# A change to a kernel

A Trainium2 kernel in raw Bass. Each change is traced through the code before it is run; then its result is given, and at the end why.

## The inputs

From the reference program:

~~~python
D_MODEL = 1024
BATCH = 1
SEQ = 512
DEPTH = 1
DEC_BATCH = 1
DEC_SEQ = 32
PAST_LEN = 256
CHUNK = 64
SSM_EXPAND = 2
D_INNER = SSM_EXPAND * D_MODEL
SSM_HEAD_DIM = 64
SSM_HEADS = D_INNER // SSM_HEAD_DIM
SSM_GROUPS = 8
SSM_HPG = SSM_HEADS // SSM_GROUPS
D_STATE = 128
SSM_CONV = 4
CONV_DIM = D_INNER + 2 * SSM_GROUPS * D_STATE
HEAD_DIM = 64
N_HEADS = D_MODEL // HEAD_DIM
N_KV_HEADS = 4
Q_PER_KV = N_HEADS // N_KV_HEADS
WINDOW = 128
PREV_CHUNKS = WINDOW // CHUNK
ROT_DIM = HEAD_DIM // 4
ROPE_THETA = 500000.0
D_FF = ((8 * D_MODEL // 3 + 255) // 256) * 256
FFN_CONV = 3
NORM_EPS = 1e-6
_IN_WIDTHS = (D_INNER, CONV_DIM, SSM_HEADS, N_HEADS * HEAD_DIM, N_KV_HEADS * HEAD_DIM, N_KV_HEADS * HEAD_DIM, 2 * D_MODEL)
IN_SPLITS = tuple(sum(_IN_WIDTHS[:i + 1]) for i in range(len(_IN_WIDTHS) - 1))
IN_WIDTH = sum(_IN_WIDTHS)
kernel_name = 'hybrid_ssd_swa_sink_convffn_stream_step'
~~~

The reference program's inputs, by name, type and shape:

~~~text
x_prompt: float32 [1, 512, 1024]
x_sample: float32 [1, 32, 1024]
cache_k: float32 [1, 1, 128, 4, 64]
cache_v: float32 [1, 1, 128, 4, 64]
state_ssm: float32 [1, 1, 32, 64, 128]
state_conv: float32 [1, 1, 3, 4096]
state_ffn_conv: float32 [1, 1, 2, 2816]
c_prompt: float32 [1, 1024]
c_sample: float32 [1, 1024]
w_ada: float32 [1, 1024, 6144]
b_ada: float32 [1, 6144]
norm_mix_pre: float32 [1, 1024]
norm_mix_post: float32 [1, 1024]
w_in: float32 [1, 1024, 9760]
ssm_conv_w: float32 [1, 4, 4096]
ssm_conv_b: float32 [1, 4096]
ssm_dt_bias: float32 [1, 32]
ssm_a_log: float32 [1, 32]
ssm_d: float32 [1, 32]
ssm_norm: float32 [1, 2048]
attn_sinks: float32 [1, 16]
w_ssm_out: float32 [1, 2048, 1024]
w_att_out: float32 [1, 1024, 1024]
w_out: float32 [1, 1024, 1024]
norm_ffn_pre: float32 [1, 1024]
norm_ffn_post: float32 [1, 1024]
w_ffn_in: float32 [1, 1024, 5632]
ffn_conv_w: float32 [1, 3, 2816]
ffn_conv_b: float32 [1, 2816]
w_ffn_out: float32 [1, 2816, 1024]
~~~

## The kernel

This version passes the check below. Parts that the changes do not touch are left out, as marked.

~~~python
from contextlib import ExitStack
import concourse.bass as bass
import numpy as np
from concourse import mybir
F32 = mybir.dt.float32
F32R = mybir.dt.float32r
ALU = mybir.AluOpType
ACT = mybir.ActivationFunctionType
AX = mybir.AxisListType
P = 128
D = 1024
KB = D // P
T, S = 512, 32
# ... lines 14 to 18 left out
GROUPS, HPG, HD, NS = 8, 4, 64, 128
GT = 6
KV, CH, WIN = 4, 64, 128
KEYS = WIN + CH
FT = 22
# ... lines 24 to 27 left out
SCAN = [(128 * c, 128) for c in range(T // 128)] + [(S0, S)]
RAW_SLOTS, HL_SLOTS = 3, 2
# ... lines 30 to 35 stand in the diff
RANGES = [(0, T, 0), (S0, S, 1)]
def halves(ap):
# ... lines 38 to 40 left out
def bcast_mid(ap, n):
    return ap.unsqueeze(2).to_broadcast((ap.shape[0], ap.shape[1], n))
def build_layer(nc, i, o, scratch):
    top = ExitStack()
    def sb(stack, name, shape, dt=F32, side=None):
        return stack.enter_context(nc.sbuf_tensor(name, shape, dt, side=side))
    def sems(stack, names):
        return [stack.enter_context(nc.semaphore(n)) for n in names.split()]
    with top:
        psum = top.enter_context(nc.psum_tensor("psum", [P, 8, 512], F32))
        ident = sb(top, "ident", [P, P])
        ones = sb(top, "ones", [P, P])
        consts = sb(top, "consts", [P, 2])
        eps_c, one_c = consts[:, 0:1], consts[:, 1:2]
        vecs = sb(top, "vecs", [P, 4, KB])
# ... lines 56 to 63 stand in the diff
        w_lo = [sb(top, f"w_lo{n}", [P, KB, P], F32R) for n in range(HL_SLOTS)]
        hp_hi = sb(top, "hp_hi", [P, KB, TW], F32R)
        hp_lo = sb(top, "hp_lo", [P, KB, TW], F32R)
        def slot(s):
            return psum[:, 2 * s:2 * s + 2, 0:HW]
        class Stream:
            def __init__(self, stack, tag, sources, base, ready, following):
                self.own, self.src, self.base = len(sources), sources + following, base
                self.raw_ready, self.hl_ready = (RAW_SLOTS, HL_AHEAD) if ready else (0, 0)
                self.landed = sems(stack, " ".join(f"{tag}_landed{n}" for n in range(RAW_SLOTS)))
                self.hi_done, self.lo_done, self.used = sems(stack, f"{tag}_hi {tag}_lo {tag}_used")
# ... lines 75 to 94 left out
            def split_hi(self, act, n):
# ... lines 96 to 99 left out
                if n in self.wait_free:
                    sem, count = self.wait_free[n]
# ... lines 102 to 139 left out
        def chain(sem):
            count = [0]
            def link(eng, ins):
                count[0] += 1
# ... lines 144 to 164 stand in the diff
        QK = NK + NQ
        DT, V0, G0 = QK, QK + 1, QK + 3
        NCH = G0 + GT
        w = Stream(top, "b", [i["w_qkv"][n] for n in range(G0)] + [group_chunk(n) for n in range(GT)],
# ... lines 169 to 178 stand in the diff
            c_th = sb(st, "c_th", [P, KB, 2])
# ... lines 180 to 190 left out
            (in_x0, in_x1, in_cc, in_c, c_s, ada_done, row_s, turn_s, sq_s, root_s, dve_s, h_s, hi_s, sq_used, const_s,
# ... lines 192 to 198 stand in the diff
                @block.sync
                def _(sp):
                    sp.dma_start(c_in[:], i["c"]).then_inc(in_cc, 16)
                    for n in range(2):
                        rows = slice(CHUNK * n, CHUNK * (n + 1))
                        sp.dma_start(x[:, rows, :], i["x"][:, rows, :]).then_inc(in_x[n], 16)
                    sp.dma_start(ident[:], i["ident"]).then_inc(in_c, 16)
                    sp.dma_start(consts[:], i["consts"]).then_inc(in_c, 16)
                    sp.dma_start(vecs[:], i["vecs"]).then_inc(in_c, 16)
# ... lines 208 to 231 stand in the diff
                        if t % CHUNK == 0:
                            act.wait_ge(in_x[t // CHUNK], 16)
# ... lines 234 to 236 left out
                    w.split_hi(act, 0)
# ... lines 238 to 246 stand in the diff
                        act.wait_ge(xr_s, t + 1)
                        if t >= 2:
                            act.wait_ge(lo_s, t - 1)
                        for (a, b, s) in ((0, T, 0), (S0, TW, 1)):
                            ins = act.activation(h[t % 2][:, a:b], xr[t % 2][:, a:b], ACT.Identity, bias=mod[:, t, s:s + 1],
# ... lines 252 to 254 left out
                        act.activation(hp_hi[:, t, :], h[t % 2][:], ACT.Copy).then_inc(hi_s, 1)
# ... lines 256 to 272 stand in the diff
                        dve.wait_ge(add_s, t)
                    w.split_lo(dve, 0)
                    dve.wait_ge(root_s, 1)
                    link(dve, dve.reciprocal(rstd[:], rstd[:]))
# ... lines 277 to 280 left out
                    scaled(0)
# ... lines 282 to 290 stand in the diff
                        if c == 0:
                            w.split_lo(dve, 1)
                        for t in range(first, first + CHUNK):
# ... lines 294 to 304 left out
                def _(pe):
# ... lines 306 to 350 stand in the diff
            w.block = FIRST * KB
            del w_hi[HL_SLOTS:], w_lo[HL_SLOTS:]
        with ExitStack() as loop_st:
# ... lines 354 to 386 left out
            class Values:
                def evac_turned(self, act, kv):
                    n, m, bank, u = self.n, 2 * self.n, self.bank + kv % 2, KV * self.turn_no + kv
# ... lines 390 to 395 left out
                def turn(self, pe, kv):
                    n, m, bank = self.n, 2 * self.n, self.bank + kv % 2
                    pe.wait_ge(self.pn_s, 2 * KV * self.turn_no + 2 * kv + 2)
                    if kv >= 2:
                        pe.wait_ge(self.pe_s, KV * self.turn_no + kv - 1)
                    for par in range(2):
                        pe.transpose(psum[:, bank, par * P:par * P + m], sc[0:m, 2 * kv + par, 0:WIN], ident[0:m, 0:m])
                        mm = pe.transpose(psum[0:n, bank, 256 + par * P:256 + par * P + m], sc[0:m, 2 * kv + par, WIN:WIN + n],
                                          ident[0:m, 0:m])
                    mm.then_inc(self.pt_s, 1)
# ... lines 406 to 428 left out
            class SampleAttention(Values):
# ... lines 430 to 435 left out
                def scores(self, pe, kv):
# ... lines 437 to 441 left out
                    for par in range(2):
                        rows = slice(64 * par, 64 * par + 64)
# ... lines 444 to 477 left out
            class PromptAttention(Values):
# ... lines 479 to 511 left out
                def exps(self, act, pair):
# ... lines 513 to 516 left out
                    for kv in range(2):
                        for par in range(2):
                            u = 4 * pair + 2 * kv + par
                            act.activation(sc[:, u, k0:KEYS], psum[:, 6 + par, KEYS * kv + k0:KEYS * kv + KEYS], ACT.Exp,
                                           bias=nmx[:, u:u + 1], scale=HD ** -0.5, accum_out=sm[:, u:u + 1])
# ... lines 522 to 533 left out
            with ExitStack() as st:
# ... lines 535 to 537 left out
                zeros = sb(st, "zeros", [P, 256])
# ... lines 539 to 541 left out
                v_sb = sb(st, "v_sb", [P, 5, 256])
# ... lines 543 to 553 left out
                ada_g1 = [sb(st, f"ada_g{n}", [P, KB, ADA_W]) for n in range(2)]
# ... lines 555 to 565 left out
                vt_s, v_s, row_done, row_s, turn_s, bias_s = sems(st, "b_vt b_v b_rowdone b_row b_turn b_bias")
# ... lines 567 to 569 left out
                with nc.Block(no_gpsimd_drain=True) as block:
                    @block.sync
                    def _(sp):
# ... lines 573 to 592 left out
                        def load_block(p, n, j):
                            ks = slice(KB // 2 * j, KB // 2 * (j + 1))
                            sp.dma_start(ada_g1[n][:, ks, :], i["w_ada"][(SHIFT2, GATE1)[p] + n, :, ks, :]).then_inc(ada_in[p], 16)
                        for n in range(RAW_SLOTS + EARLY, NCH):
# ... lines 597 to 605 left out
                            if j < QK:
                                sp.wait_ge(rope_s, j + 1)
                                r = qk_rot[j % 2]
                                if j < NK:
                                    for a in range(2):
                                        rows, kv = slice(64 * a, 64 * a + 64), 2 * j + a
# ... lines 612 to 623 left out
                        sp.dma_start(o["v_s"][WIN - S:WIN, :], v_sb[0:S, 4, :]).then_inc(copy_s, 16)
# ... lines 625 to 637 left out
                        sp.dma_start(scratch["att"][:, :, S0:TW], oc[:, :, 0:S]).then_inc(sample_out, 16)
                    @block.gpsimd
                    def _(pool):
                        pool.memset(zeros[:], 0.0).then_inc(init_s, 1)
# ... lines 642 to 646 left out
                            w.split_lo(pool, n)
# ... lines 648 to 657 stand in the diff
                            if n == AT + 3:
                                at.evac_out(act)
                            act.wait_ge(w.used, n + 1)
                            if n < QK:
                                if n >= 2:
                                    act.wait_ge(rope_s, n - 1)
                                act.activation(halves(qk[n % 2][:]), prod(n), ACT.Copy).then_inc(evac_s, 1)
                            elif n == DT:
                                act.wait_ge(in_s, 80)
                                act.activation(halves(dt_v[:]), psum[0:32, 2 * (n % 2):2 * (n % 2) + 2, 0:HW], ACT.Identity,
                                               bias=dt_par[:, 0:1]).then_inc(evac_s, 1)
# ... lines 669 to 671 left out
                                act.wait_ge(e_s, 2)
# ... lines 673 to 679 stand in the diff
                                if n == G0:
                                    act.wait_ge(acs_s, 1)
                                    for ci, (c0, L) in enumerate(SCAN):
                                        act.activation(edt[:, c0:c0 + L], acs[:, c0:c0 + L], ACT.Exp, scale=-1.0,
                                                       bias=acs[:, c0 + L - 1:c0 + L]).then_inc(sc_s, 1)
# ... lines 685 to 691 stand in the diff
                                    at.evac_turned(act, 1)
# ... lines 693 to 696 left out
                    def _(dve):
                        link = chain(dve_s)
                        dve.wait_ge(in_s, 80)
                        link(dve, dve.tensor_scalar(gp_all[:, :, 0:GP_CTX], gp_all[:, :, 0:GP_CTX], 0.5, None, ALU.mult))
                        for n in range(QK):
# ... lines 702 to 710 left out
                            dve.tensor_tensor(qk_rot[n % 2][:], qk_rot[n % 2][:], t_cos[n % 2][:], ALU.add).then_inc(rope_s, 1)
# ... lines 712 to 716 left out
                        link(dve, dve.scalar_tensor_tensor(out=dt[:], in0=dt_v[:], scalar=0.0, in1=dt_l[:], op0=ALU.max, op1=ALU.add))
                        link(dve, dve.tensor_scalar(da[:], dt[:], a_exp[:], -1.0, ALU.mult, ALU.mult))
                        for c0, L in SCAN:
                            ins = dve.tensor_tensor_scan(acs[:, c0:c0 + L], ones[0:32, 0:L], da[:, c0:c0 + L], 0.0,
                                                         ALU.mult, ALU.add)
                        ins.then_inc(acs_s, 1)
# ... lines 723 to 729 stand in the diff
                        for ci, (c0, L) in enumerate(SCAN):
                            ins = dve.tensor_copy(tok_all[0:L, :, ci, :, :],
# ... lines 732 to 738 stand in the diff
                        at.maxima(dve)
                        at.normalise(dve)
                    @block.tensor
                    def _(pe):
                        for n in range(NCH):
                            if n >= 2:
                                pe.wait_ge(evac_s, n - 1)
                            for k in range(KB):
                                if n >= EARLY:
                                    w.multiply(pe, slot(n % 2), hp_hi[:, k, :], hp_lo[:, k, :], k == 0, k == KB - 1)
                                if V0 < n <= G0 and k == 3:
# ... lines 750 to 758 stand in the diff
                                    pe.wait_ge(rope_s, QK - 1)
# ... lines 760 to 773 stand in the diff
                                    pe.wait_ge(bias_s, 1)
# ... lines 775 to 778 left out
                                if u in (0, 1, 3, 5):
                                    at.turn(pe, (u + 1) // 2)
                                elif u == 7:
                                    at.values(pe)
# ... lines 783 to 798 stand in the diff
            with ExitStack() as st:
# ... lines 800 to 816 left out
                (conv_s, tap_s, th_s, silu_s, eb_s, cdec_s, tr_s, xd_s, bt_s, w_s, xt_s, dif_s, dece_s, y_s, ds_s,
                 ye_s, hst_s, evac_s, yout_s, gout_s, acsb_s, dve_s, h0_s, cbe_s, cout_s, ctx_s, last_in) = sems(st, names)
# ... lines 819 to 976 left out
                def scan_output(dve, g, c):
# ... lines 978 to 981 left out
                    for t in range(2):
                        ins = dve.scalar_tensor_tensor(out=y[:, t, c0:c0 + L], in0=cv[:, 2 + t, c0:c0 + L],
# ... lines 984 to 986 left out
                def scan_state(dve, g, c):
# ... lines 988 to 993 left out
                    for r in range(HPG):
                        ins = dve.scalar_tensor_tensor(out=h_[:, r, :], in0=h_[:, r, :], scalar=e_b[:, r, c0 + L - 1:c0 + L],
# ... lines 996 to 1002 left out
                def dve_group(dve, g, link):
                    at.turn_no = g
                    def taps(t, ks):
                        if ks[0] == 1:
                            dve.wait_ge(tap_s, 4 * g + t + 1)
                        for k in ks:
                            ins = dve.scalar_tensor_tensor(
# ... lines 1010 to 1286 left out
        with ExitStack() as st:
# ... lines 1288 to 1597 left out
            mod_row = sb(st, "mod_row_o", [P, 2, ADA_W])
            with ExitStack() as ms:
                w_hi += [sb(ms, f"wt_hi{n}", [P, KB, P], F32R) for n in range(4)]
                w_lo += [sb(ms, f"wt_lo{n}", [P, KB, P], F32R) for n in range(4)]
                ada = [sb(ms, f"ada_o{n}", [P, KB // 2, ADA_W]) for n in range(4)]
# ... lines 1603 to 1618 left out
                (add_s, ev_s, sqo_s, oss_s, sqx_s, ssx_s, root_s, x_s, h_s, hhi_s, dve_s, hlo_s) = sems(
                    ms, "o_add o_ev o_sqo o_oss o_sqx o_ssx o_root o_x o_h o_hhi o_dve o_hlo")
# ... lines 1621 to 1627 stand in the diff
                        def load_ada(p):
                            if p >= 4:
                                sp.wait_ge(row_done, p // 2 - 1)
                            sp.dma_start(ada[p % 4][:], i["w_ada"][SCALE2 + p // 2][:, KB // 2 * (p % 2):KB // 2 * (p % 2 + 1), :]).then_inc(
                                in_ada[p % 4], 16)
# ... lines 1633 to 1683 left out
                    def _(act):
                        def out_tile(h, m):
                            e = OUT.index((h, m))
                            bank = 2 * (m % 2) + h
# ... lines 1688 to 1693 left out
                            act.activation(sqo[e % 2], psum[:, bank, 0:HW], ACT.Square).then_inc(sqo_s, 1)
                            act.activation(half_of(mrg[:, m, :], h), psum[:, bank, 0:HW], ACT.Copy).then_inc(ev_s, 1)
                        def root_of(bank, h):
                            act.activation(half_of(rs, h), psum[:, bank, 0:HW], ACT.Sqrt, bias=eps_c, scale=1.0 / D).then_inc(root_s, 1)
# ... lines 1698 to 1703 left out
                        def square(c):
                            h, t = divmod(c, KB)
                            act.wait_ge(x_s, c + 1)
# ... lines 1707 to 1717 stand in the diff
                            act.activation(half_of(hq_hi[:, t, :], h), tmp[c % 3][:, 0:HW], ACT.Copy).then_inc(hhi_s, 1)
# ... lines 1719 to 1723 left out
                        out_tile(1, 1)
# ... lines 1725 to 1731 stand in the diff
                        w.split_hi(act, F0 + 2)
                        square(1)
# ... lines 1734 to 1740 stand in the diff
                        square(5)
# ... lines 1742 to 1756 left out
                        out_root(1)
# ... lines 1758 to 1768 stand in the diff
                    def _(dve):
                        link = chain(dve_s)
                        def add_out(h, m):
# ... lines 1772 to 1776 left out
                            dve.tensor_tensor(total, sqo[(e - 1) % 2] if m == 1 else total, sqo[e % 2], ALU.add).then_inc(add_s, 1)
                        def reciprocal(count, bank, h):
                            dve.wait_ge(root_s, count)
                            link(dve, dve.reciprocal(psum[:, bank, 0:HW], half_of(rs, h)))
                        def residual(c):
# ... lines 1782 to 1785 left out
                            for c0, L, g in HALF_RANGES[h]:
                                ins = dve.scalar_tensor_tensor(out=mrg[:, t, c0:c0 + L], in0=mrg[:, t, c0:c0 + L],
# ... lines 1788 to 1811 left out
                        for t in range(5, 8):
# ... lines 1813 to 1819 stand in the diff
                        modulated(0)
# ... lines 1821 to 1837 left out
                    def _(pe):
# ... lines 1839 to 1847 left out
                        def row_steps(p):
# ... lines 1849 to 1857 stand in the diff
                            for k in range(KB):
# ... lines 1859 to 1865 left out
                        for m in range(2, KB):
# ... lines 1867 to 1877 left out
                            if m == 3:
                                x_squares(0)
# ... lines 1880 to 1889 stand in the diff
                            f, up = divmod(n, 2)
                            return 2 * (2 * up + f % 2)
                        for n in range(4):
# ... lines 1893 to 1905 left out
                            elif n == 2:
                                for c in range(10, 16):
# ... lines 1908 to 1914 stand in the diff
                                w.half(pe, psum[:, ffn_bank(n) + 1, 0:HW], F0 + n, k, hq_hi, hq_lo, 1, w.used)
# ... lines 1916 to 1918 left out
            tile_s, = sems(st, "z_tile")
            wide_hi = sb(st, "wide_hi", [P, FT - KB, TW], F32R)
            wide_lo = sb(st, "wide_lo", [P, FT - KB, TW], F32R)
            with ExitStack() as ms:
# ... lines 1923 to 1926 left out
                (in_s, fe_s, fcv_s, fth_s, fsl_s, ff_s, fhi_s, flo_s, fst_s, dve_s, z_s, o_s) = sems(
# ... lines 1928 to 1936 left out
                with nc.Block(no_gpsimd_drain=True) as block:
# ... lines 1938 to 1980 left out
                    def _(dve):
                        link = chain(dve_s)
# ... lines 1983 to 2024 left out
            with ExitStack() as ms:
# ... lines 2026 to 2033 left out
                LAST = KB - 1
                with nc.Block(no_gpsimd_drain=True) as block:
# ... lines 2036 to 2057 left out
                    def _(act):
                        n = 3
                        for m in range(LAST):
# ... lines 2061 to 2067 left out
                            act.activation(halves(fo[:, m, :]), slot(m % 2), ACT.Copy).then_inc(ev_s, 1)
# ... lines 2069 to 2073 left out
                        for p, (c0, L, bank, sbank) in enumerate(PARTS):
                            act.wait_ge(part_s, p + 1)
                            act.activation(sq[1][:, c0:c0 + L], psum[:, bank, 0:L], ACT.Square).then_inc(sq7_s, 1)
# ... lines 2077 to 2082 left out
                            act.activation(rs0[:, c0:c0 + L], psum[:, sbank, 0:L], ACT.Sqrt, bias=eps_c, scale=1.0 / D).then_inc(root_s, 1)
                    @block.vector
                    def _(dve):
                        link = chain(dve_s)
                        def gated(t):
                            for c0, L, g in RANGES:
# ... lines 2089 to 2095 stand in the diff
                            dve.tensor_tensor(sq_sum[:], sq[0][:] if t == 1 else sq_sum[:], sq[t % 2][:], ALU.add).then_inc(add_s, 1)
                            dve.wait_ge(add_s, t)
# ... lines 2098 to 2100 left out
                        for p, (c0, L, _, sbank) in enumerate(PARTS):
# ... lines 2102 to 2105 left out
                            for t in range(KB):
# ... lines 2107 to 2109 left out
                                else:
                                    link(dve, dve.tensor_tensor(f, f, psum[:, sbank, 0:L], ALU.mult))
                                    dve.tensor_tensor(y, y, f, ALU.add).then_inc(y_s, 1)
                    @block.tensor
                    def _(pe):
                        for m in range(1, LAST):
                            if m >= 2:
                                pe.wait_ge(ev_s, m - 1)
                            for k in range(FT):
# ... lines 2119 to 2127 stand in the diff
                            return pe.matmul(psum[:, sbank, 0:L], ones[:], src[:, c0:c0 + L], start=first, stop=not first)
                        for p, (c0, L, bank, _) in enumerate(PARTS):
                            for k in range(FT):
                                n, kk = divmod(LAST * FT + k, KB)
                                if p == 0 and kk == 0:
# ... lines 2133 to 2154 left out
def kernel(**inputs):
# ... lines 2156 to 2165 left out
    at = np.cumsum([0, inner, conv_dim, n_heads, 1024, 256, 256, 2048])
# ... lines 2167 to 2178 left out
    ada = a["w_ada"][0].reshape(KB, P, 6 * D // ADA_W, ADA_W).transpose(2, 1, 0, 3)
# ... lines 2180 to 2194 left out
    inv = (f32(theta) ** (-np.arange(half, dtype=f32) / f32(half))).astype(f32)
    ang = (pos[None, :] * inv[:, None]).astype(f32)
    cos, sin = np.ones((P, TW), f32), np.zeros((P, TW), f32)
    for b in (0, 64):
        for j in range(half):
            cos[b + j] = cos[b + half + j] = np.cos(ang[j])
            sin[b + j], sin[b + half + j] = -np.sin(ang[j]), np.sin(ang[j])
    sk = a["attn_sinks"][0].reshape(KV, 2, 2)
# ... lines 2203 to 2211 stand in the diff
        x=x, c=c, pick_rows=pick_rows, ident=np.eye(P, dtype=f32), consts=consts, mask_u=np.triu(np.ones((P, P), f32)),
        vecs=np.stack([columns(a[n][0]) for n in ("norm_mix_pre", "norm_mix_post", "norm_ffn_pre", "norm_ffn_post")], 1),
        b_ada=columns(a["b_ada"][0]), w_ada=ada, w_qkv=np.concatenate([chunks(w_k), chunks(w_q), chunks(w_dt), chunks(w_v)]),
        w_grp=w_grp, w_gate=gc, w_att=w_att, w_ssm=chunks(a["w_ssm_out"][0]), w_out=chunks(a["w_out"][0]),
        w_ffn_in=w_ffn_in, w_ffn_out=w_ffn_out, gp=gp, fpar=fpar, cos=cos, sin=sin,
        dt_par=np.stack([a["ssm_dt_bias"][0], a["ssm_a_log"][0]], 1), sinks=sinks, sinks_s=sinks_s, state=state,
# ... lines 2218 to 2232 left out
    def rows(cols):
        return got["y"][:, :, cols].transpose(2, 1, 0).reshape(1, -1, D)
# ... lines 2235 to 2248 left out
~~~

## The check

Each version is built for the chip and then run in the instruction-level simulator with its race detector on. The run must end, and the outputs must be finite and agree with the reference within bounds. A version can fail by a data race, a semaphore race, a deadlock, NaN or inf, wrong values, a read of memory that it has not written, or a refusal by the build. The simulator fills memory that was never written with NaN and refuses most reads of bytes that still belong to an earlier tile.

## Change 1, to the kernel above

~~~diff
--- before.py
+++ after.py
@@ -30,6 +30,8 @@
 Y_SLOTS = 4
 WIDE = 384
 QUADS, CW = 4, 32
+PLACES = 4
+C_AT = 2 * (PLACES - 1)
 HL_AHEAD = 1
 ADA_W = 512
 (SHIFT1, SCALE1, GATE1, SHIFT2, SCALE2, GATE2) = range(0, 6 * D // ADA_W, D // ADA_W)
@@ -56,8 +58,8 @@
         mod = sb(top, "mod", [P, 48, 2])
         gain = sb(top, "gain", [P, 2, KB, 2])
         gate = sb(top, "gate", [P, 2, KB, 2])
-        c_silu = sb(top, "c_silu", [P, KB, CW])
-        pick_rows = sb(top, "pick_rows", [P, 2])
+        c_silu = sb(top, "c_silu", [P, KB, C_AT + CW])
+        pick_rows = sb(top, "pick_rows", [P, 2 * PLACES])
         b_ada = sb(top, "b_ada", [P, 48])
         raw_w = [sb(top, f"raw_w{n}", [P, D]) for n in range(RAW_SLOTS)]
         w_hi = [sb(top, f"w_hi{n}", [P, KB, P], F32R) for n in range(HL_SLOTS)]
@@ -144,21 +146,26 @@
                 ins.then_inc(sem, 1)
                 eng.wait_ge(sem, count[0])
             return link
-        def modulation_step(pe, bank, block, k):
-            q = k % QUADS
-            return pe.matmul(psum[CW * q:CW * (q + 1), bank, :], c_silu[:, k, :], block[:, k, :], start=k < QUADS,
-                             stop=k >= KB - QUADS)
-        def turn_rows(pe, bank, col, row):
+        def modulation_step(pe, bank, rows, k, place, first, last):
+            q, at = k % QUADS, C_AT - 2 * place
+            return pe.matmul(psum[CW * q:CW * (q + 1), bank, :], c_silu[:, k, at:at + CW], rows, start=first and k < QUADS,
+                             stop=last and k >= KB - QUADS)
+        def turn_rows(pe, bank, col, row, places):
             for b in range(ADA_W // P):
-                mm = pe.matmul(psum[:, bank, col + 2 * b:col + 2 * b + 2], row[:, b * P:(b + 1) * P], pick_rows[:], start=True,
+                at = col + 2 * places * b
+                mm = pe.matmul(psum[:, bank, at:at + 2 * places], row[:, b * P:(b + 1) * P], pick_rows[:, 0:2 * places], start=True,
                                stop=True)
             return mm
-        def add_bias(dve, first, count, bank, col=0):
-            return dve.tensor_tensor(mod[:, first:first + count, :], psum[:, bank, col:col + 2 * count].rearrange("p (a b) -> p a b", b=2),
-                                     bcast_mid(b_ada[:, first:first + count], 2), ALU.add)
+        def add_bias(dve, first, rows, bank, col, places, place=0):
+            blocks = ADA_W // P
+            found = psum[:, bank, col:col + 2 * places * blocks].rearrange("p (b j s) -> p j b s", b=blocks, j=places)
+            out, bias = mod[:, first:first + blocks * rows, :], b_ada[:, first:first + blocks * rows]
+            return dve.tensor_tensor(out.rearrange("p (j b) s -> p j b s", j=rows), found[:, place:place + rows],
+                                     bias.rearrange("p (j b) -> p j b", j=rows).unsqueeze(3).to_broadcast((P, rows, blocks, 2)),
+                                     ALU.add)
         sample_out, = sems(top, "sample_out")
         late_st = ExitStack()
-        late_row = sb(late_st, "late_row", [P, 4, ADA_W], side="right")
+        late_row = sb(late_st, "late_row", [P, 2, ADA_W], side="right")
         def group_chunk(n):
             return i["w_grp"][bass.ds(n * P, P), :]
         NK, NQ = 2, 8
@@ -169,10 +176,11 @@
                    0, False, [group_chunk(GT + n) for n in range(RAW_SLOTS)])
         with ExitStack() as st:
             CHUNK = KB // 2
-            UP = [(SCALE1, 16), (SHIFT1, 0), (SCALE1 + 1, 24), (SHIFT1 + 1, 8)]
-            MOD_BANK = [2, 3, 7, 7]
+            ROWS = [SCALE1, SHIFT1, SCALE1 + 1, SHIFT1 + 1]
+            UP = [0, 16]
+            MOD_BANK = [2, 7]
             FIRST = 3
-            ada = [sb(st, f"ada{n}", [P, KB, ADA_W]) for n in range(len(UP))]
+            ada = [sb(st, f"ada{n}", [P, KB, ADA_W]) for n in range(len(ROWS))]
             mod_row = late_row
             x = sb(st, "x", [P, KB, TW])
             c_in = sb(st, "c_in", [P, KB, 2])
@@ -192,7 +200,7 @@
              lo_s, add_s, pad_s, recip_s, xr_s, gain_s) = sems(
                 st, "a_x0 a_x1 a_cc a_c a_silu a_ada_done a_row a_turn a_sq a_root a_dve a_h a_hi a_squsd a_const a_lo a_add a_pad"
                     " a_recip a_xr a_gain")
-            in_ada = sems(st, " ".join(f"a_ada{n}" for n in range(2 * len(UP))))
+            in_ada = sems(st, " ".join(f"a_ada{n}" for n in range(2 * len(ROWS))))
             in_x = [in_x0, in_x1]
             first_sem = in_x0.num
             with nc.Block(no_gpsimd_drain=True) as block:
@@ -208,24 +216,25 @@
                     sp.dma_start(pick_rows[:], i["pick_rows"]).then_inc(in_c, 16)
                     sp.dma_start(b_ada[:], i["b_ada"]).then_inc(in_c, 16)
                     w.load(sp, 0)
-                    for n in range(2 * len(UP)):
+                    for n in range(2 * len(ROWS)):
                         if n in (2, 5):
                             w.load(sp, 1 if n == 2 else 2)
                         a, ks = n // 2, slice(KB // 2 * (n % 2), KB // 2 * (n % 2 + 1))
-                        sp.dma_start(ada[a][:, ks, :], i["w_ada"][UP[a][0], :, ks, :]).then_inc(in_ada[n], 16)
+                        sp.dma_start(ada[a][:, ks, :], i["w_ada"][ROWS[a], :, ks, :]).then_inc(in_ada[n], 16)
                     for n in range(RAW_SLOTS, RAW_SLOTS + FIRST):
                         w.load(sp, n)
                 @block.gpsimd
                 def _(pool):
-                    pool.memset(c_silu[:, :, 2:CW], 0.0).then_inc(pad_s, 1)
+                    pool.memset(c_silu[:, :, 0:C_AT], 0.0).then_inc(pad_s, 1)
+                    pool.memset(c_silu[:, :, C_AT + 2:], 0.0).then_inc(pad_s, 1)
                     pool.memset(ones[:], 1.0).then_inc(const_s, 1)
                     pool.memset(h[0][:, T:S0], 0.0).then_inc(const_s, 1)
                     pool.memset(h[1][:, T:S0], 0.0).then_inc(const_s, 1)
                 @block.scalar
                 def _(act):
-                    def take_row(a):
-                        act.wait_ge(ada_done, a + 1)
-                        act.activation(mod_row[:, a, :], psum[:, MOD_BANK[a], :], ACT.Copy).then_inc(row_s, 1)
+                    def take_rows(c):
+                        act.wait_ge(ada_done, c + 1)
+                        act.activation(mod_row[:, c, :], psum[:, MOD_BANK[c], :], ACT.Copy).then_inc(row_s, 1)
                     act.wait_ge(in_cc, 16)
                     act.activation(c_th[:], c_in[:], ACT.Tanh, scale=0.5).then_inc(c_s, 1)
                     for t in range(KB):
@@ -238,9 +247,8 @@
                     act.wait_ge(in_c, 80)
                     act.wait_ge(sq_used, 1)
                     act.activation(halves(rstd[:]), slot(0), ACT.Sqrt, bias=eps_c, scale=1.0 / D).then_inc(root_s, 1)
-                    take_row(0)
                     w.split_hi(act, 1)
-                    take_row(1)
+                    take_rows(0)
                     act.wait_ge(const_s, 3)
                     for t in range(KB):
                         act.wait_ge(gain_s, t // CHUNK + 1)
@@ -256,17 +264,16 @@
                         if t == 1:
                             w.split_hi(act, 2)
                         if t == CHUNK - 1:
-                            take_row(2)
-                            take_row(3)
+                            take_rows(1)
                         if t in (CHUNK + 1, CHUNK + 3):
                             w.split_hi(act, FIRST + (t - CHUNK - 1) // 2)
                 @block.vector
                 def _(dve):
                     link = chain(dve_s)
                     dve.wait_ge(c_s, 1)
-                    link(dve, dve.scalar_tensor_tensor(out=c_silu[:, :, 0:2], in0=c_th[:], scalar=1.0, in1=c_in[:],
+                    link(dve, dve.scalar_tensor_tensor(out=c_silu[:, :, C_AT:C_AT + 2], in0=c_th[:], scalar=1.0, in1=c_in[:],
                                                        op0=ALU.add, op1=ALU.mult))
-                    dve.tensor_scalar(c_silu[:, :, 0:2], c_silu[:, :, 0:2], 0.5, None, ALU.mult).then_inc(c_s, 1)
+                    dve.tensor_scalar(c_silu[:, :, C_AT:C_AT + 2], c_silu[:, :, C_AT:C_AT + 2], 0.5, None, ALU.mult).then_inc(c_s, 1)
                     for t in range(1, KB):
                         dve.wait_ge(sq_s, t + 1)
                         dve.tensor_tensor(rstd[:], sq[0][:] if t == 1 else rstd[:], sq[t % 2][:], ALU.add).then_inc(add_s, 1)
@@ -282,9 +289,9 @@
                     scaled(1)
                     for c in range(2):
                         first = CHUNK * c
-                        dve.wait_ge(turn_s, 2 * c + 2)
-                        link(dve, add_bias(dve, first, CHUNK, 6, UP[2 * c + 1][1]))
-                        link(dve, add_bias(dve, KB + first, CHUNK, 6, UP[2 * c][1]))
+                        dve.wait_ge(turn_s, c + 1)
+                        link(dve, add_bias(dve, first, 1, 6, UP[c], 2, 1))
+                        link(dve, add_bias(dve, KB + first, 1, 6, UP[c], 2, 0))
                         dve.scalar_tensor_tensor(out=gain[:, 0, first:first + CHUNK], in0=mod[:, KB + first:KB + first + CHUNK, :],
                                                  scalar=1.0, in1=bcast_mid(vecs[:, 0, first:first + CHUNK], 2), op0=ALU.add,
                                                  op1=ALU.mult).then_inc(gain_s, 1)
@@ -306,45 +313,42 @@
                     def half_block(a, j):
                         pe.wait_ge(in_ada[2 * a + j], 16)
                         for k in range(KB // 2 * j, KB // 2 * (j + 1)):
-                            mm = modulation_step(pe, MOD_BANK[a], ada[a], k)
+                            mm = modulation_step(pe, MOD_BANK[a // 2], ada[a][:, k, :], k, a % 2, a % 2 == 0, a % 2 == 1)
                         return mm
                     def rows(k, tiles):
                         pe.wait_ge(lo_s, k + 1)
                         for n in tiles:
                             for hh in range(2):
                                 w.half(pe, psum[:, 2 * n + hh, 0:HW], n, k, hp_hi, hp_lo, hh, w.used if hh == 1 else None)
-                    def turn(a):
-                        pe.wait_ge(row_s, a + 1)
-                        turn_rows(pe, 6, UP[a][1], mod_row[:, a, :]).then_inc(turn_s, 1)
+                    def turn(c):
+                        pe.wait_ge(row_s, c + 1)
+                        turn_rows(pe, 6, UP[c], mod_row[:, c, :], 2).then_inc(turn_s, 1)
                     pe.wait_ge(c_s, 2)
-                    pe.wait_ge(pad_s, 1)
+                    pe.wait_ge(pad_s, 2)
                     half_block(0, 0)
-                    half_block(0, 1).then_inc(ada_done, 1)
+                    half_block(0, 1)
                     pe.wait_ge(const_s, 1)
                     pe.wait_ge(add_s, KB - 1)
                     for hh in range(2):
                         mm = pe.matmul(psum[:, hh, 0:HW], ones[:], rstd[:, hh * HW:(hh + 1) * HW], start=True, stop=True)
                     mm.then_inc(sq_used, 1)
                     half_block(1, 0)
+                    half_block(1, 1).then_inc(ada_done, 1)
                     pe.wait_ge(in_c, 80)
                     turn(0)
-                    half_block(1, 1).then_inc(ada_done, 1)
-                    turn(1)
                     pe.wait_ge(root_s, 1)
                     rows(0, range(2))
                     rows(1, range(2))
                     half_block(2, 0)
-                    half_block(2, 1).then_inc(ada_done, 1)
+                    half_block(2, 1)
                     rows(2, range(2))
                     for k in range(3):
                         rows(k, (2,))
-                    pe.wait_ge(row_s, 3)
                     half_block(3, 0)
                     half_block(3, 1).then_inc(ada_done, 1)
                     pe.wait_ge(gain_s, 1)
                     rows(3, range(1))
-                    turn(2)
-                    turn(3)
+                    turn(1)
                     rows(3, range(1, FIRST))
                     for k in range(CHUNK, KB):
                         rows(k, range(FIRST))
@@ -648,10 +652,6 @@
                         w.all_split(pool)
                     @block.scalar
                     def _(act):
-                        def take_rows(p):
-                            for j in range(2):
-                                act.wait_ge(row_done, 2 * p + j + 1)
-                                act.activation(late_row[:, 2 - 2 * p + j, :], psum[:, 6 - 2 * p + j, :], ACT.Copy).then_inc(row_s, 1)
                         for n in range(NCH):
                             if n >= EARLY:
                                 w.split_hi(act, n + 2)
@@ -673,7 +673,6 @@
                                 act.activation(dt_l[:], dt_e[:], ACT.Ln, bias=one_c[0:32]).then_inc(e_s, 1)
                             elif n < G0:
                                 if n == V0:
-                                    take_rows(0)
                                     act.wait_ge(rope_s, QK)
                                 act.activation(halves(qk[n % 2][:]), slot(n % 2), ACT.Copy).then_inc(evac_s, 1)
                             else:
@@ -685,7 +684,8 @@
                                     act.wait_ge(init_s, 5)
                                 act.activation(halves(raw[:, n - G0, LEAD:]), slot(n % 2), ACT.Copy).then_inc(evac_s, 1)
                                 if n == AT - 1:
-                                    take_rows(1)
+                                    act.wait_ge(row_done, 4)
+                                    act.activation(late_row[:, 0, :], psum[:, 6, :], ACT.Copy).then_inc(row_s, 1)
                                 if n == AT + 1:
                                     at.exps(act)
                                     at.evac_turned(act, 0)
@@ -723,7 +723,7 @@
                         for j in range(2):
                             dve.wait_ge(vt_s, j + 1)
                             dve.tensor_copy(v_sb[:, 0:4, j * P:(j + 1) * P], psum[:, 4 + j, :].rearrange("p (a c) -> p a c", a=4))
-                            dve.tensor_copy(v_sb[0:S, 4, j * P:(j + 1) * P], psum[0:S, 6 + j, 0:P]).then_inc(v_s, 1)
+                            dve.tensor_copy(v_sb[0:S, 4, j * P:(j + 1) * P], psum[0:S, 7, j * P:(j + 1) * P]).then_inc(v_s, 1)
                         dve.wait_ge(sc_s, 5)
                         dve.tensor_scalar(nacs[:], acs[:], -1.0, None, ALU.mult).then_inc(sc_s, 1)
                         dve.wait_ge(tr_s, 1)
@@ -732,7 +732,7 @@
                                             psum[0:L, 7, 96 * ci:96 * ci + 96].rearrange("p (a g r) -> p g a r", a=3, g=GROUPS))
                         ins.then_inc(tok_s, 1)
                         dve.wait_ge(turn_s, 1)
-                        link(dve, add_bias(dve, 2 * KB, 2 * KB, 6))
+                        link(dve, add_bias(dve, 2 * KB, 4, 6, 0, PLACES))
                         dve.tensor_tensor(gate[:, 0], mod[:, 2 * KB:3 * KB, :], bcast_mid(vecs[:, 1, :], 2), ALU.mult).then_inc(bias_s, 1)
                         for kv in range(KV):
                             at.evac_scores(dve, kv)
@@ -750,9 +750,10 @@
                                     j = n - 1 - V0
                                     pe.wait_ge(evac_s, n)
                                     pe.wait_ge(rope_s, QK)
-                                    pe.wait_ge(row_s, 2)
+                                    if j == 1:
+                                        pe.wait_ge(v_s, 1)
                                     for a, (c0, L) in enumerate(SCAN):
-                                        out = psum[0:L, 4 + j, a * P:a * P + P] if a < 4 else psum[0:L, 6 + j, 0:P]
+                                        out = psum[0:L, 4 + j, a * P:a * P + P] if a < 4 else psum[0:L, 7, j * P:j * P + P]
                                         mm = pe.transpose(out, qk[(n - 1) % 2][:, c0:c0 + L], ident[:])
                                     mm.then_inc(vt_s, 1)
                                 if n == DT + 1 and k == 2:
@@ -760,14 +761,13 @@
                                     pe.wait_ge(ada_in[0], 64)
                                     for j in range(2):
                                         for kk in range(KB):
-                                            mm = modulation_step(pe, 6 + j, ada_g1[j], kk)
+                                            mm = modulation_step(pe, 6, ada_g1[j][:, kk, :], kk, 2 + j, j == 0, False)
                                         mm.then_inc(row_done, 1)
                                 if n == AT - 1 and k == 4:
-                                    pe.wait_ge(v_s, 2)
                                     pe.wait_ge(ada_in[1], 64)
                                     for j in range(2):
                                         for kk in range(KB):
-                                            mm = modulation_step(pe, 4 + j, ada_g1[j], kk)
+                                            mm = modulation_step(pe, 6, ada_g1[j][:, kk, :], kk, j, False, j == 1)
                                         mm.then_inc(row_done, 1)
                                 if n == AT + 1 and k == 1:
                                     pe.wait_ge(tok_s, 1)
@@ -783,16 +783,14 @@
                             if n == AT:
                                 pe.wait_ge(sc_s, 6)
                                 pe.wait_ge(rope_s, QK)
+                                pe.wait_ge(v_s, 2)
                                 for ci, (c0, L) in enumerate(SCAN):
                                     for a, src in enumerate((dt, edt, nacs)):
                                         mm = pe.transpose(psum[0:L, 7, 96 * ci + 32 * a:96 * ci + 32 * a + 32],
                                                           src[:, c0:c0 + L], ident[0:32, 0:32])
                                 mm.then_inc(tr_s, 1)
-                                for j in (2, 3, 0, 1):
-                                    if j < 2:
-                                        pe.wait_ge(row_s, 2 + j + 1)
-                                    mm = turn_rows(pe, 6, 8 * j, late_row[:, j, :])
-                                mm.then_inc(turn_s, 1)
+                                pe.wait_ge(row_s, 1)
+                                turn_rows(pe, 6, 0, late_row[:, 0, :], PLACES).then_inc(turn_s, 1)
             late_st.close()
             mrg_st = ExitStack()
             mrg = sb(mrg_st, "mrg", [P, KB, TW], side="right")
@@ -1621,7 +1619,7 @@
                 x_in = sems(ms, " ".join(f"o_xin{n}" for n in range(4)))
                 in_ada = sems(ms, " ".join(f"o_ada{n}" for n in range(4)))
                 row_done, row_s, turn_s = sems(ms, "o_rowdone o_row o_turn")
-                ROW_BANK = (5, 7, 1, 3)
+                ROW_BANK = (5, 1)
                 with nc.Block(no_gpsimd_drain=True) as block:
                     @block.sync
                     def _(sp):
@@ -1707,11 +1705,9 @@
                             if c >= 4:
                                 act.wait_ge(ssx_s, c - 3)
                             act.activation(sqx[c % 4], half_of(mrg[:, t, :], h), ACT.Square).then_inc(sqx_s, 1)
-                        def row(a):
-                            act.wait_ge(row_done, a + 1)
-                            if a >= 2:
-                                act.wait_ge(turn_s, 1)
-                            act.activation(mod_row[:, a % 2, :], psum[:, ROW_BANK[a], :], ACT.Copy).then_inc(row_s, 1)
+                        def rows(c):
+                            act.wait_ge(row_done, 2 * c + 2)
+                            act.activation(mod_row[:, c, :], psum[:, ROW_BANK[c], :], ACT.Copy).then_inc(row_s, 1)
                         def h_hi(c):
                             h, t = divmod(c, KB)
                             act.wait_ge(h_s, c + 1)
@@ -1725,7 +1721,6 @@
                         for m in range(2, KB):
                             w.split_hi(act, O0 + m + 2)
                             out_tile(0, m)
-                        row(0)
                         out_root(0)
                         out_tile(1, 2)
                         square(0)
@@ -1734,7 +1729,7 @@
                         out_tile(1, 3)
                         square(2)
                         square(3)
-                        row(1)
+                        rows(0)
                         w.split_hi(act, F0 + 3)
                         square(4)
                         out_tile(1, 4)
@@ -1758,11 +1753,10 @@
                         w.split_hi(act, F0 + 5)
                         for c in range(8, 12):
                             square(c)
-                        row(2)
                         for c in range(12, 16):
                             square(c)
                         x_root(1)
-                        row(3)
+                        rows(1)
                         for c in range(8, 16):
                             h_hi(c)
                     @block.vector
@@ -1813,7 +1807,7 @@
                             residual(t)
                         add_out(1, 4)
                         dve.wait_ge(turn_s, 1)
-                        link(dve, add_bias(dve, 4 * KB, KB, 0))
+                        link(dve, add_bias(dve, 4 * KB, 2, 0, 0, 2))
                         link(dve, dve.scalar_tensor_tensor(out=gain[:, 1], in0=mod[:, 4 * KB:5 * KB, :], scalar=1.0,
                                                            in1=bcast_mid(vecs[:, 2, :], 2), op0=ALU.add, op1=ALU.mult))
                         reciprocal(2, X_BANK[0], 0)
@@ -1849,9 +1843,7 @@
                             a = p // 2
                             pe.wait_ge(in_ada[p % 4], 16 * (p // 4 + 1))
                             for k in range(KB // 2 * (p % 2), KB // 2 * (p % 2 + 1)):
-                                q = k % QUADS
-                                mm = pe.matmul(psum[CW * q:CW * (q + 1), ROW_BANK[a], :], c_silu[:, k, :], ada[p % 4][:, k % 4, :],
-                                               start=k < QUADS, stop=k >= KB - QUADS)
+                                mm = modulation_step(pe, ROW_BANK[a // 2], ada[p % 4][:, k % 4, :], k, a % 2, a % 2 == 0, a % 2 == 1)
                             if p % 2:
                                 mm.then_inc(row_done, 1)
                         for m in range(2):
@@ -1880,10 +1872,8 @@
                                 x_squares(1)
                             elif m == 4:
                                 pe.wait_ge(ev_s, evicted(0, KB - 1))
-                                for a in range(2):
-                                    pe.wait_ge(row_s, a + 1)
-                                    mm = turn_rows(pe, 0, 8 * a, mod_row[:, a, :])
-                                mm.then_inc(turn_s, 1)
+                                pe.wait_ge(row_s, 1)
+                                turn_rows(pe, 0, 0, mod_row[:, 0, :], 2).then_inc(turn_s, 1)
                                 for c in range(3, 7):
                                     x_squares(c)
                         def ffn_bank(n):
@@ -1908,7 +1898,7 @@
                                     x_squares(c)
                                 row_steps(6)
                                 row_steps(7)
-                        pe.wait_ge(row_s, 4)
+                        pe.wait_ge(row_s, 2)
                         for k in range(KB):
                             pe.wait_ge(hlo_s, KB + k + 1)
                             for n in range(3):
@@ -2089,7 +2079,7 @@
                                 ins = dve.tensor_scalar(fo[:, t, c0:c0 + L], fo[:, t, c0:c0 + L], gate[:, 1, t, g:g + 1], None, ALU.mult)
                             ins.then_inc(gated_s, 1)
                         dve.wait_ge(turn_s, 1)
-                        link(dve, add_bias(dve, 5 * KB, KB, 6))
+                        link(dve, add_bias(dve, 5 * KB, 2, 6, 0, 2))
                         link(dve, dve.tensor_tensor(gate[:, 1], mod[:, 5 * KB:6 * KB, :], bcast_mid(vecs[:, 3, :], 2), ALU.mult))
                         for t in range(1, LAST):
                             dve.wait_ge(sq_s, t + 1)
@@ -2119,9 +2109,7 @@
                                 w.multiply(pe, slot(m % 2), wide(k, 0), wide(k, 1), k == 0, k == FT - 1,
                                            tile_s if k == FT - 1 else None)
                             if m == 1:
-                                for a in range(2):
-                                    mm = turn_rows(pe, 6, 8 * a, mod_row[:, a, :])
-                                mm.then_inc(turn_s, 1)
+                                turn_rows(pe, 6, 0, mod_row[:, 1, :], 2).then_inc(turn_s, 1)
                         pe.wait_ge(ev_s, LAST - 1)
                         def add_up(p, src, first):
                             c0, L, _, sbank = PARTS[p]
@@ -2203,9 +2191,10 @@
     sinks = np.repeat(sk.transpose(1, 0, 2).reshape(2, 2 * KV), CH, axis=0)
     sinks_s = np.concatenate([np.repeat(sk.transpose(1, 0, 2).reshape(2, 2 * KV), S, axis=0)] * 2, axis=0)
     state = a["state_ssm"][0, 0].reshape(GROUPS, HPG * HD, NS).transpose(0, 2, 1).reshape(GROUPS * P, HPG * HD)
-    pick_rows = np.zeros((P, 2), f32)
+    pick_rows = np.zeros((P, 2 * PLACES), f32)
     for q in range(QUADS):
-        pick_rows[CW * q, 0] = pick_rows[CW * q + 1, 1] = 1.0
+        for j in range(2 * PLACES):
+            pick_rows[CW * q + j, j] = 1.0
     consts = np.zeros((P, 2), f32)
     consts[:, 0], consts[:, 1] = EPS, 1.0
     ins = dict(
~~~

### Trace

1. Hunks in order.
 - Constants: `PLACES = 4`, so `C_AT = 6`.
 - `c_silu` goes to 38 columns per k, `pick_rows` to 8 columns.
 - `modulation_step`, `turn_rows` and `add_bias` are rewritten; `late_row` goes from 4 to 2 rows.
 - First block: `ROWS`, `UP = [0, 16]`, `MOD_BANK = [2, 7]`, two pad memsets, `take_rows`, counts of `ada_done`, `row_s`, `turn_s`, PE order.
 - Second block: early row copy removed, one copy of bank 6 at `AT - 1`; v sample rows move to bank 7; waits on `row_s` and `v_s` move; one turn of four places.
 - Out block: `ROW_BANK = (5, 1)`, `rows(c)`, `row_steps`, turn in bank 0.
 - Last block: turn in bank 6 from `mod_row[:, 1]`.
 - Host: `pick_rows` built for 8 columns.

2. Window arithmetic. Place j uses `at = 6 - 2*j`, so the data columns 6 and 7 fall at window positions 2j and 2j+1. Place 0 reads 6:38, place 3 reads 0:32, both inside 38. Output partition is 32q+2j+s. Other window columns are zero, so a place adds zero to the others' rows. The memsets cover 0:6 and 8:38, DVE writes 6:8, and PE waits `c_s` 2 and `pad_s` 2, the total of two increments. Every byte is written before the first read.

3. Accumulate flags. `start=first and k < QUADS` gives one start per quadrant, on the first place only; k=4..7 and the later places add. The Trainium skill's PSUM page states that clearing is per bank and 32-partition quadrant, so starts at q=1..3 do not erase q=0. `stop` comes on the last place. The full bank is defined: 4 quadrants of 32 rows by 512 columns.

4. Turn and bias. `pick_rows[32*q + j, j] = 1` sums the four quadrants into column j. For 2 places, block b lands at `col + 4*b`, 16 columns in all; `UP` 0 and 16 are disjoint. For 4 places, 32 columns. The view "(b j s)" has strides 2*places, 2, 1, matching. Operands have three free dims of equal shape (rows, 4, 2), with one PSUM input to a VectorE op and an fp32 SBUF output. Both are legal.

5. Row numbers. `SHIFT1..GATE2` are 0,2,4,6,8,10. Place 1 of the first block is SHIFT1, added to mod 0..3 for c=0; place 0 is SCALE1, added to mod 8..11. c=1 gives 4..7 and 12..15. Second block: loads are SHIFT2 for p=0 at places 2,3 and GATE1 for p=1 at places 0,1; `add_bias(dve, 2*KB, 4, ...)` writes mod 16..31 in order GATE1, SHIFT2. Out block: SCALE2 goes to mod 32..39 and GATE2 to 40..47. All agree.

6. First block, bank 2. Does anything write bank 2 before ACT reads it? The sums go to banks 0 and 1. `half_block(1, 1)` gives `ada_done` 1, ACT copies and gives `row_s` 1, `turn(0)` waits for it, and `rows(0, range(2))` touches bank 2 only afterwards. ACT's sqrt precedes the copy and needs only `sq_used`, issued earlier by PE, so no cycle forms.

7. First block, bank 6. `turn(1)` writes the bank DVE reads for c=0. PE waits `gain_s` 1 first, and that increment follows both linked `add_bias` calls. Closed. Bank 7 holds both places of c=1; the removed `row_s` 3 wait guarded a reuse that no longer exists. ACT reaches `take_rows(1)` at t=3, while PE needs only `lo_s` 3 before `half_block(3, 1)`; `hi_s` for t=0..2 is already issued.

8. Second block, numbers: QK=10, DT=10, V0=11, G0=13. Rows start in bank 6 at n=11, k=2. The v transposes run at n=12 and 13: j=0 writes bank 4 and bank 7 columns 0:128, j=1 bank 5 and bank 7 columns 128:256. Could j=1 collide with DVE's read of bank 7 for j=0? `if j == 1: pe.wait_ge(v_s, 1)`, raised by that very read, closes it. DVE's earlier work needs ACT at n=10, already past, so the wait is reachable.

9. The `v_s` 2 wait left `AT - 1`, where banks 4 and 5 are no longer written, and stands at n == AT before the bank 7 transposes. Bank 6: `row_done` 4, then ACT's copy and `row_s` 1, then `turn_rows` into bank 6, then `turn_s` 1 and DVE. `row_done` still counts 1 to 4, as SP's reload could use; the SP wait itself is left out.

10. Out block. `rows(0)` waits `row_done` 2, `rows(1)` waits 4. `mod_row[:, 0]` and `[:, 1]` are written once each, so the dropped `turn_s` wait guards nothing. Reads of bank 5 now come after `square(3)`, where row 0 formerly left it before `out_root(0)`. Would `x_squares(0)` at m == 3 write bank 5 in that interval? That depends on `X_BANK`, which is left out, as are the waits inside `x_squares`. The printed turn at m == 4 waits `row_s` 1, so FFN's later use of bank 5 is ordered. The m == 3 write is the open point.

11. Bank 1 now carries row steps 4 to 7. FFN first halves use 0, 4, 2, 6. Second halves use `ffn_bank(n) + 1`, with bank 1 for n=0, after `pe.wait_ge(row_s, 2)`. ACT issues `rows(1)` after `x_root(1)`, whose squares PE issues before that wait, so there is no cycle. Last block: GATE2 comes from `mod_row[:, 1]`, written in an earlier block.

12. Space. `c_silu` grows 192 bytes and `pick_rows` 24 bytes per partition, while `late_row` gives back 4096 while it lives. After `late_st.close()` only the small growth remains; the total cannot be formed.

13. Weighing. Printed lines show consistent layout, flags and counts. The riskiest new printed access is the j=1 transpose into bank 7, closed by the `v_s` 1 wait. The unresolved one is bank 5's longer hold in the out block, which would be a PSUM overlap if `X_BANK[0]` is 5; no printed line shows this. The forecast is a pass, with that reservation.

Verdict before the run: it passes the check (chance of passing: 67 in 100).

### Result

The version passed the check. It also gave the right result on a Trainium2 chip.

## Why change 1 passed

A near version failed with a data race:

~~~text
PsumBankConflict: PSUM bank conflict (core 0): PE WRITE(psum) and the earlier DVE READ(psum) both use PSUM bank 7, partitions 0-31, and nothing orders them: the earlier instruction is DVE instruction #88 and engine PE is only synchronized with DVE instructions through #79.
Prior Instruction I-913 : DVE TensorCopy out=[dt.float32@v_sb_set+1024:[[1280, 32], [1, 128]]] in=[dt.float32@psum_set+3584:[[4096, 32], [1, 128]]]  update:S[b_v]++1
[cut]
~~~

From that version to this one:

~~~diff
--- before.py
+++ after.py
@@ -751,4 +751,6 @@
                                     pe.wait_ge(evac_s, n)
                                     pe.wait_ge(rope_s, QK)
+                                    if j == 1:
+                                        pe.wait_ge(v_s, 1)
                                     for a, (c0, L) in enumerate(SCAN):
                                         out = psum[0:L, 4 + j, a * P:a * P + P] if a < 4 else psum[0:L, 7, j * P:j * P + P]
~~~

The riskiest spot is PSUM bank 7 in the second block. Before the change, the v sample rows went to `psum[0:L, 6 + j, 0:P]`, so j=0 used bank 6 and j=1 bank 7. Now both go to `psum[0:L, 7, j * P:j * P + P]`. At n=12 PE writes columns 0:128, which DVE copies to `v_sb`. At n=13 PE writes columns 128:256 of the same bank, partitions 0-31.

The columns are disjoint, but the PSUM page of the Trainium skill makes the collision unit the bank × 32-partition quadrant. `pe.wait_ge(evac_s, n)` follows ACT, and `pe.wait_ge(rope_s, QK)` follows earlier DVE work, so neither covers this copy. `if j == 1: pe.wait_ge(v_s, 1)` does, because the copy itself raises `v_s`. It cannot hang: that copy needs only work issued before n=13.

The near version lacks exactly those two lines. Its message names the DVE read `psum_set+3584` (bank 7, column 0; 32 × 128) into `v_sb_set+1024`, which is the j=0 copy with `S[b_v]++1`. PE was synchronized only through DVE #79, and the copy is #88. The message as shown does not name the PE write, but the two added lines stand directly before the j=1 transposes and the writes to bank 7 at n == AT already wait for `v_s` 2, so it is the j=1 sample transpose. The later `pe.wait_ge(v_s, 2)` at n == AT guards the next writes to bank 7.

The trace in hindsight. The forecast was right. Step 8 decided it, and the near version's message confirms the same hazard and closing wait. Two side claims are false, without effect. Step 6: ACT's sqrt "needs only `sq_used`"; `act.wait_ge(in_c, 80)` stands before it too. Step 7: "PE needs only `lo_s` 3 before `half_block(3, 1)`"; PE also waits `root_s` 1 and the `in_ada` semaphores.

Steps 9 and 10 rested partly on left-out lines: the SP wait on `row_done`, the value of `X_BANK` and the waits in `x_squares`. The simulator pass shows that no bank 5 conflict was reported; the correct chip result is one run and does not prove that order.

To carry over. When outputs that had separate PSUM banks are packed into disjoint columns of one bank, check that each later PE write waits for the other engine's read of the earlier columns, by bank and 32-partition quadrant. A wait on a different engine that has not itself waited for that read, or on earlier work of the same engine, does not cover it.
